# A change to a kernel

A Trainium2 kernel in raw Bass. Each change is traced through the code before it is run; then its result is given, and at the end why.

## The inputs

From the reference program:

~~~python
D_MODEL = 2048
BATCH = 1
SEQ = 256
DEPTH = 1
DEC_BATCH = 1
DEC_SEQ = 64
PAST_LEN = 256
CHUNK = 64
M_HEADS = 8
M_DK = 128
M_DV = 128
F_BIAS = 3.0
A_HEADS = 8
A_KV = 2
A_DH = 128
I_HEADS = 8
I_DH = 64
TOPK_MAX = 256
Q_BLOCK = 128
N_MEM = 256
C_HEADS = 4
C_DH = 256
N_BRANCH = 3
BRANCH_W = 1024
D_FF = 5632
CONV_W = 3
ROPE_THETA = 500000.0
ROPE_FRAC = 4
EPS = 1e-6
NEG = -1e30
IN_SPLITS = (M_HEADS * M_DK, M_HEADS * M_DK, M_HEADS * M_DV, M_HEADS * M_DV, M_HEADS, M_HEADS,
             A_HEADS * A_DH, A_KV * A_DH, A_KV * A_DH, I_HEADS * I_DH, I_DH, I_HEADS,
             C_HEADS * C_DH, N_BRANCH * D_MODEL)
IN_WIDTH = sum(IN_SPLITS)
kernel_name = "hybrid_mlstm_dsa_memxattn_convffn_step"
_drawn_inputs = setup_inputs
def setup_inputs(seed: int = 0) -> dict:
    key = jax.random.key(seed)
    ks = jax.random.split(key, 28)
    f32 = jnp.float32
    def nrm(k, shape, scale=1.0):
        return jax.random.normal(k, shape, f32) * scale
    F2 = 2 * D_FF
    return {
        "x_prompt": nrm(ks[0], (BATCH, SEQ, D_MODEL)),
        "x_sample": nrm(ks[1], (DEC_BATCH, DEC_SEQ, D_MODEL)),
        "mem_prompt": nrm(ks[2], (BATCH, N_MEM, D_MODEL)),
        "cache_dsa_k": nrm(ks[3], (DEPTH, DEC_BATCH, PAST_LEN, A_KV, A_DH)),
        "cache_dsa_v": nrm(ks[4], (DEPTH, DEC_BATCH, PAST_LEN, A_KV, A_DH)),
        "cache_dsa_kidx": nrm(ks[5], (DEPTH, DEC_BATCH, PAST_LEN, I_DH)),
        "state_mlstm_C": nrm(ks[6], (DEPTH, DEC_BATCH, M_HEADS, M_DV, M_DK), M_DK ** -0.5),
        "state_mlstm_n": nrm(ks[7], (DEPTH, DEC_BATCH, M_HEADS, M_DK), M_DK ** -0.5),
        "state_mlstm_m": nrm(ks[8], (DEPTH, DEC_BATCH, M_HEADS)),
        "state_ffn_conv": nrm(ks[9], (DEPTH, DEC_BATCH, CONV_W - 1, F2)),
        "cache_mem_k": nrm(ks[10], (DEPTH, DEC_BATCH, N_MEM, C_HEADS, C_DH)),
        "cache_mem_v": nrm(ks[11], (DEPTH, DEC_BATCH, N_MEM, C_HEADS, C_DH)),
        "g_mix": 1.0 + nrm(ks[12], (DEPTH, D_MODEL), 0.05),
        "w_in": nrm(ks[13], (DEPTH, D_MODEL, IN_WIDTH), D_MODEL ** -0.5),
        "b_igate": nrm(ks[14], (DEPTH, M_HEADS), 0.1),
        "b_fgate": F_BIAS + nrm(ks[15], (DEPTH, M_HEADS), 0.5),
        "w_branch": nrm(ks[16], (DEPTH, N_BRANCH, BRANCH_W, D_MODEL), BRANCH_W ** -0.5),
        "w_out": nrm(ks[17], (DEPTH, D_MODEL, D_MODEL), D_MODEL ** -0.5),
        "g_mem": 1.0 + nrm(ks[18], (DEPTH, D_MODEL), 0.05),
        "w_mem_kv": nrm(ks[19], (DEPTH, D_MODEL, 2 * C_HEADS * C_DH), D_MODEL ** -0.5),
        "g_ffn": 1.0 + nrm(ks[20], (DEPTH, D_MODEL), 0.05),
        "w_up": nrm(ks[21], (DEPTH, D_MODEL, F2), D_MODEL ** -0.5),
        "conv_w": nrm(ks[22], (DEPTH, CONV_W, F2), CONV_W ** -0.5),
        "conv_b": nrm(ks[23], (DEPTH, F2), 0.02),
        "w_down": nrm(ks[24], (DEPTH, D_FF, D_MODEL), D_FF ** -0.5),
        "g_final": 1.0 + nrm(ks[25], (D_MODEL,), 0.05),
    }
def setup_inputs(seed=0):
    import zlib
    import numpy as np
    out = dict(_drawn_inputs(seed))
    spreads = {}
    factors = {'conv_b': 4.487}
    for name, (base, spread) in spreads.items():
        noise = np.random.default_rng([zlib.crc32(name.encode()), seed]).standard_normal(out[name].shape)
        drawn = base * np.exp(spread * noise) if base else spread * noise
        out[name] = __import__('jax').numpy.asarray(drawn.astype(out[name].dtype))
    for name, factor in factors.items():
        out[name] = (out[name] * factor).astype(out[name].dtype)
    return out
~~~

## The kernel

This version passes the check below. Parts that the changes do not touch are left out, as marked.

~~~python
from contextlib import ExitStack, contextmanager
import numpy as np
import concourse.bass as bass
from concourse import mybir
F32 = mybir.dt.float32
F32R = mybir.dt.float32r
ACT = mybir.ActivationFunctionType
ALU = mybir.AluOpType
AX = mybir.AxisListType
ds = bass.ds
P = 128
D = 2048
TP, TS = 256, 64
T = TP + TS
PAST = 256
SS = PAST + TS
CH = 64
NCH = T // CH
KT = D // P
# ... lines 20 to 24 left out
GT = FT // GROUPS
# ... lines 26 to 40 left out
UK = 8
# ... lines 42 to 53 left out
KEYS = P + TP
# ... lines 55 to 74 left out
SWAP64 = [(n + 8) % 16 if n < 16 else n for n in range(32)]
# ... lines 76 to 96 left out
class Steps:
    def __init__(self, eng, sem):
        self.eng, self.sem, self.n, self.base = eng, sem, 0, 0
    def did(self, ins):
        ins.then_inc(self.sem, 1)
        self.n += 1
    def settle(self):
        self.eng.wait_ge(self.sem, self.base + self.n)
# ... lines 105 to 134 left out
def layer(nc, a, o):
    with ExitStack() as ctx:
# ... lines 137 to 146 left out
        def at(name, off, shape, dt=F32):
# ... lines 148 to 163 left out
        bhi = [at(f"branch_hi{n}", r, [8, T], F32R) for n, r in enumerate((R_BA, R_BB, R_BC))]
        blo = [at(f"branch_lo{n}", r + 8 * T * 4, [8, T], F32R) for n, r in enumerate((R_BA, R_BB, R_BC))]
        K = at("shape_consts", R_K, [CW])
# ... lines 167 to 197 left out
        cq_all = wc("c_q_features", [2, 2, T + CH])
# ... lines 199 to 203 left out
        kTp = wb("kT_prompt", [2, TP])
        kTs = wb("kT_sample", [2, SS])
        vnp = wb("v_prompt", [2, 256])
        vns = wb("v_new", [256])
        cvB = wb("cache_v", [2, 256])
        iw = wb("index_weights", [3, IH])
# ... lines 210 to 218 stand in the diff
        rls = rb("relu_sample", [2, SS])
# ... lines 220 to 225 stand in the diff
        g_i, g_f, g_1, lf = (ra(n, [T]) for n in ("gate_i", "gate_f", "gate_tmp", "log_f"))
        mrow, arow, zrow = ra("m_rows", [T]), ra("ig_minus_b", [T]), ra("zeros", [T])
        wa = Region(R_W, R_WB)
        a_all = wa("a_features", [2, 4, T + CH])
        a_buf = a_all[:, :, :, 0:T]
        DE = wa("decays", [2, XW])
        kw = wa("k_weighted", [3, P])
        vt = wa("v_tokens", [3, P + 4])
        SD = wa("scores_decayed", [KEYS + P])
# ... lines 235 to 240 left out
        qp = wp("q_prompt", [2, 2, TP])
        qs = wp("q_sample", [2, 2, TS])
        qsh = wp("q_swapped", [T])
        wq = Region(R_W, R_W + 4 * 4 * T)
        pp = wq("probs_prompt", [2, KEYS])
        ps = wq("probs_sample", [3 * P])
        q_st = wq("q_stats", [3, 5])
        wt = Region(R_W + 2 * 4 * 4 * (T + CH), R_W + 2 * 4 * 4 * (T + CH) + 4 * (2 * KEYS + 3 * P))
        pTp = wt("probsT_prompt", [2, KEYS])
# ... lines 250 to 270 left out
        hgs = at("h_scaled_sample", R_BA + KT * TP * 4, [KT, TS])
        ytok = at("y_tokens", R_XN, [3, D])
        gates = nc.dram_tensor("gate_scratch", (MH, 2, XW), F32, kind="Internal").ap()
        psum = [ctx.enter_context(nc.psum_tensor(f"bank{n}", [P, 512], F32)) for n in range(8)]
        G, M = psum[0:2], psum[2:8]
        y_banks = M[0:5] + G
        K_BANKS = (M[4], M[5], M[2], M[3])
        def sem(name):
            return ctx.enter_context(nc.semaphore(name))
        tables_in, cache_in, gains_in, ident_in, rows_in = (sem(n) for n in ("tables_in", "cache_in", "gains_in", "identity_in",
                                                                             "rows_in"))
        mem_in, x_in = [sem(f"mem_in{n}") for n in range(4)], [sem(f"x_in{n}") for n in range(4)]
        mem_first, raw_first, hi_first, lo_first = (sem(n + "_first") for n in ("mem", "raw", "w_hi", "w_lo"))
        raw_in = [sem(f"raw_in{n}") for n in range(RING)]
        w_hi, w_lo, w_used = sem("w_hi"), sem("w_lo"), sem("w_used")
        bank_read = [sem("bank_read0"), sem("bank_read1")]
        act_own, dve_own = sem("act_own"), sem("dve_own")
        sp_passed, pool_passed, dve_passed = (sem(n) for n in ("sp_passed", "pool_passed", "dve_passed"))
        mm_hi, mm_lo = (sem("mem_" + n) for n in ("hi", "lo"))
        t_ones, t_zero, t_sq, t_red, t_sum, t_tot, t_inv, t_dg, t_row, x_red, x_sum, p_own = (
            sem(n) for n in ("sqrt_ones", "zeros", "squares", "mem_square_parts", "mem_square_sums", "totals", "inverse_rms", "inverse_diagonal", "inverse_rows",
                             "x_square_parts", "x_square_sums", "pool_own"))
# ... lines 293 to 298 stand in the diff
        c_sc, c_nm, c_exp, c_pn, c_pt, c_pTa, c_pTd, c_pv, c_hi, c_lo = (sem("c_" + n) for n in (
            "scores", "negmax", "exp", "probs", "transposes", "pT_act", "pT_dve", "values", "hi", "lo"))
        b_vx, b_gx, b_v, b_if, b_iw, b_sw, b_rp, b_kio, b_vo = (
            sem("b_" + n) for n in ("v_transposed", "gates_transposed", "v_tokens", "if_rows",
                                    "index_w", "swapped", "roped", "k_out", "v_out"))
        i_lg, i_relu, i_acc = (sem("i_" + n) for n in ("logits", "relu", "score"))
        g_0, g_f8, g_l, g_a, g_X, g_xo, g_mo = (sem("g_" + n) for n in ("zeros", "f_rows", "ln", "ig_minus_b", "rows",
                                                                         "rows_out", "m_out"))
        a_dm, a_De, a_s0, a_vn, a_sd, a_tok, a_s1, a_dn, a_hn, a_hT, a_co, a_cn, a_ga, a_hi, a_lo, a_out = (
            sem("a_" + n) for n in ("masked", "decays", "scores", "v_tokens", "decayed", "values", "states", "denominators",
                                    "h_tokens", "h_turned", "C_prompt", "C_sample", "gated", "hi", "lo", "C_out"))
        g_e = sem("g_exp_minus_m")
        a_de, a_cs = ([sem(f"a_{n}{e}") for e in range(2)] for n in ("rows_in", "state_in"))
        r_own, q_sw, q_rope, q_sc, q_nm, q_exp, q_pn, q_pt, q_pT, q_pv, q_hi, q_lo = (
            sem("q_" + n) for n in ("rotating", "swapped", "roped", "scores", "negmax", "exp", "probs",
                                    "transposes", "pT", "values", "hi", "lo"))
        m_sum, m_hi, m_lo = (sem("m_" + n) for n in ("sum", "hi", "lo"))
        f_us, f_ext, f_c0, f_conv, f_th, f_y, f_hi, f_lo, f_rms = (
            sem("f_" + n) for n in ("state", "ext", "tap2", "conv", "tanh", "y", "hi", "lo", "rms"))
        h_sq, h_sum, h_hi, h_lo, h_g = (sem("h_" + n) for n in ("square", "square_sum", "hi", "lo", "scaled"))
        y_T, y_act, y_dve, y_out, u_out = (
            sem(n) for n in ("y_transposed", "y_tokens_act", "y_tokens_dve", "y_out", "u_out"))
# ... lines 321 to 323 left out
        def y_store(eng, n):
# ... lines 325 to 327 left out
            if u < 2:
                c = slice(half * (D // 2), (half + 1) * (D // 2))
# ... lines 330 to 337 left out
        def _(sp):
# ... lines 339 to 403 left out
            for g in range(GROUPS):
# ... lines 405 to 409 left out
                parts = ((0, UK * P), (UK * P, GT * P))
# ... lines 411 to 423 left out
            sp.wait_ge(b_kio, 48)
# ... lines 425 to 429 left out
        def _(pe):
            pe.sem_inc(w_used, RING)
            pe.sem_inc(c_pv, 2)
            def multiply(pl, t, units, n, m=P, parts=None, each=None, c0=0, between=None):
# ... lines 434 to 436 left out
                for un, (j, hi, lo, k0, nk) in enumerate(units):
                    if un and parts is not None:
                        pe.wait_ge(*parts)
# ... lines 440 to 479 left out
            def mm(out, lhsT, rhs, first=True, last=True):
                return pe.matmul(out, lhsT, rhs, start=first, stop=last)
            def square_sums(n, starts):
                pe.wait_ge(ident_in, 16)
                pe.wait_ge(x_sum if n else t_sum, 1)
                for u, t in enumerate(starts):
                    last = mm(M[n][:, u:u + 1], sq_sum[:, n, t:t + P], K[:, C_ONE:C_ONE + 1])
                last.then_inc(t_tot, 1)
            def inverse_rows(n, width):
                pe.wait_ge(t_dg, n + 1)
                mm(M[n][:, 0:width], K[:, C_ONE:C_ONE + P], diag[:, 0:width]).then_inc(t_row, 1)
            def c_scores(h):
# ... lines 492 to 495 left out
                for t in range(2):
                    for d in range(2):
                        mm(M[1][:, t * NMEM:(t + 1) * NMEM], cq[:, h % 2, d, t * P:t * P + P], kf[:, h, d, :], d == 0, d == 1)
                pe.wait_ge(c_pad, 1)
                for d in range(2):
                    last = mm(M[2][:, 0:NMEM], cq_all[:, h % 2, d, TP:TP + P], ckT[:, d, :], d == 0, d == 1)
# ... lines 502 to 510 left out
            def c_values(h):
# ... lines 512 to 516 left out
                for d in range(2):
                    b = M[3 + d]
                    for m in range(2):
                        mm(b[:, 0:TP], mv[:, h, m, d * P:d * P + P], c_pT[:, m, 0:TP], m == 0, m == 1)
                    for m in range(2):
                        last = mm(b[:, TP:T], cv[:, m, d * P:d * P + P], c_pT[:, m, TP:T], m == 0, m == 1)
# ... lines 523 to 528 left out
            for j, (kind, h, un) in enumerate(KV_UNITS):
# ... lines 530 to 550 left out
            for t in range(9):
                tile_x(pl, t, 2 * t, c0=CH if 1 <= t < 5 else 0)
                for name, h in C_SLOTS.get(2 * CHD + t, ()):
                    stages[name](h)
                if t == 4:
                    pe.wait_ge(c_lo, 2 * CHD + 2)
                    pe.wait_ge(cache_in, 64)
                    pe.wait_ge(b_if, 1)
                    for u in range(3):
                        n = P if u < 2 else TS
                        last = turn(M[2][0:n, u * 32:u * 32 + 32], ifw[0:32, u * P:u * P + n])
                    last.then_inc(b_gx, 1)
                if t == 5:
                    pe.wait_ge(g_a, 1)
                    for u in range(3):
                        n = P if u < 2 else TS
                        turn(M[1][0:n, 32 + u * MH:32 + u * MH + MH], mrow[0:MH, u * P:u * P + n])
                        last = turn(M[1][0:n, u * MH:u * MH + MH], arow[0:MH, u * P:u * P + n])
                    last.then_inc(b_gx, 1)
# ... lines 570 to 585 stand in the diff
                q, k, v = (a_all[:, e, n, :] for n in range(3))
                pe.wait_ge(a_pad, 1)
                pe.wait_ge(bank_read[pl.bank(1)], pl.bank_read(1))
                pe.wait_ge(bank_read[pl.bank(2)], pl.bank_read(2))
                pe.wait_ge(a_cs[e], i * 16 + 16)
                for s in range(3):
                    turn(M[0][:, s * P:s * P + P], k[:, s * P:s * P + P])
                mm(M[2][:, 0:TP], k[:, 0:P], q[:, 0:TP])
                mm(M[2][:, TP:KEYS], k[:, P:TP], q[:, P:TP])
                mm(M[2][:, KEYS:KEYS + P], k[:, TP:TP + P], q[:, TP:TP + P])
# ... lines 596 to 598 left out
            def a_values(h, e):
# ... lines 600 to 604 left out
                mm(out[0], SD[:, 0:P], v[0])
                mm(out[1], SD[:, P:TP], v[0], True, False)
                mm(out[1], SD[:, TP:KEYS], v[1], False, True)
                mm(out[2], SD[:, KEYS:KEYS + P], v[2], True, False)
                mm(out[2], qi[:, :], cs[:, e, 0:P + 1], False, True).then_inc(a_tok, 1)
                mm(M[3][:, 0:P + 1], w[0], v[0], True, False)
                mm(M[3][:, 0:P + 1], w[1], v[1], False, True)
                mm(M[3][:, P + 1:2 * P + 2], w[2], v[2]).then_inc(a_s1, 1)
# ... lines 613 to 619 left out
            for t in range(4):
                tile_x(pl, t, 2 * t)
                if t == 0:
# ... lines 623 to 627 left out
                    for j in range(2):
                        for u in range(2):
                            turn(M[0][:, u * 256 + j * P:u * 256 + j * P + P], vraw[:, j, u * P:u * P + P])
                        last = turn(M[1][0:TS, j * P:j * P + P], vraw[:, j, TP:T])
# ... lines 632 to 655 left out
            def q_scores(i):
# ... lines 657 to 660 left out
                for e in range(2):
                    q = qp[:, i % 2, e, :]
                    mm(M[e][:, 0:P], q[:, 0:P], kTp[:, j, 0:P])
                    mm(M[e][:, P:KEYS], q[:, P:TP], kTp[:, j, :])
                mm(M[2][:, 0:SS], qs[:, i % 2, :, :].rearrange("p e t -> p (e t)"), kTs[:, j, :]).then_inc(q_sc, 1)
# ... lines 666 to 678 left out
            def q_values(i):
# ... lines 680 to 687 left out
                mm(M[4][:, 0:P], vns[:, v], pTs[:, 2 * P:3 * P], False, True).then_inc(q_pv, 1)
# ... lines 689 to 722 left out
            with pe.Fori(0, KT // 2) as i:
                pl = place(U_O, T_O, i, 4, 2)
                for e in range(2):
                    multiply(pl, e, [(2 * e, mghi, mglo, 0, UK), (2 * e + 1, mghi, mglo, UK, UK)], T,
                             parts=(m_lo, KT + 1))
            pl = place(U_F, T_F)
            pe.wait_ge(h_lo, UK)
            def h_sums():
                pe.wait_ge(h_sum, KT + 1)
                mm(M[0][:, 0:T], K[:, C_ONE:C_ONE + P], hacc[:, 0:T]).then_inc(sums, 1)
# ... lines 733 to 786 left out
        def _(act):
# ... lines 788 to 796 left out
            def read_tile(pl, t, j, out, m=P, n=T, func=ACT.Copy, scale=1.0, bias=None):
# ... lines 798 to 800 left out
                act.activation(out, G[b][0:m, 0:n], func, scale=scale, **kw_).then_inc(bank_read[b], 1)
# ... lines 802 to 884 left out
            def relus(n):
                for e in range(2):
                    act.wait_ge(i_lg, 4 * n + e + 1)
                    if n:
                        act.wait_ge(i_acc, 6 * (n - 1) + 2 * e + 2)
                    act.activation(rlp[:, e, :], M[3 + e][:, 0:KEYS], ACT.Relu, scale=0.125).then_inc(i_relu, 1)
                for e in range(2):
                    act.wait_ge(i_lg, 4 * n + e + 3)
                    if n:
                        act.wait_ge(i_acc, 6 * (n - 1) + e + 5)
                    act.activation(rls[0:TS, e, :], M[(5, 0)[e]][0:TS, 0:SS], ACT.Relu, scale=0.125).then_inc(i_relu, 1)
            pl = place(U_B, T_B)
            for t in range(9):
# ... lines 898 to 901 left out
                if 1 <= t < 5:
                    act.copy(iqT[:, t - 1, CH:T], G[b][:, CH:T]).then_inc(bank_read[b], 1)
                elif 5 <= t < 7:
                    act.copy(kTp[:, t - 5, :], G[b][:, 0:TP])
                    act.copy(kTs[:, t - 5, PAST:SS], G[b][:, TP:T]).then_inc(bank_read[b], 1)
# ... lines 907 to 920 left out
                if t == 7:
                    act.wait_ge(b_iw, 2)
                    act.activation(ecol[:, 0:2, :], M[1][:, 32:32 + 2 * MH].rearrange("p (u c) -> p u c", u=2), ACT.Exp, scale=-1.0)
                    act.activation(ecol[0:TS, 2, :], M[1][0:TS, 32 + 2 * MH:32 + 3 * MH], ACT.Exp, scale=-1.0).then_inc(g_e, 1)
# ... lines 925 to 950 left out
            def a_head(pl, h, e, lo, stored):
                for t in range(4):
                    split(pl, 2 * t, 2 * t + 1)
                    if t == 0:
                        if h is not None:
                            a_exps(h, 1 - e)
                        if lo is not None:
                            act.wait_ge(a_lo, lo)
# ... lines 959 to 961 left out
                        else:
# ... lines 963 to 966 left out
                            act.copy(vns[0:TS, :], M[1][0:TS, 0:256]).then_inc(b_v, 1)
# ... lines 968 to 1007 left out
            act.wait_ge(b_kio, 48)
            for t in range(AH):
# ... lines 1010 to 1019 left out
                act.copy(qs[:, i % 2, e, :], G[b][:, TP:T]).then_inc(bank_read[b], 1)
# ... lines 1021 to 1133 left out
        def _(dve):
# ... lines 1135 to 1146 left out
            def read_tile(pl, t, j, out, m=P, n=T):
                dve.wait_ge(w_used, pl.through(j))
                b = pl.bank(t)
                dve.tensor_copy(out, G[b][0:m, 0:n]).then_inc(bank_read[b], 1)
            def lo_part(out, x, hi, done):
                dve.tensor_tensor(out, x, f32(hi), ALU.subtract).then_inc(done, 1)
            def rms(which, n, total, v):
                dve.tensor_scalar(v[:, 0, 0:n], total, 1.0 / D, EPS, ALU.mult, ALU.add).then_inc(variances, 1)
# ... lines 1155 to 1167 left out
            def square_part(n):
# ... lines 1169 to 1172 left out
                dve.tensor_tensor(sq_part[:, n, 0:NMEM], x[:, 0:NMEM], x[:, NMEM:512], ALU.add).then_inc(t_red, 1)
            def square_sum():
# ... lines 1175 to 1177 left out
                dve.tensor_tensor(sq_sum[:, 0, 0:NMEM], sq_part[:, 0, 0:NMEM], sq_part[:, 1, 0:NMEM], ALU.add).then_inc(t_sum, 1)
# ... lines 1179 to 1197 left out
            def k_features(h):
                dve.wait_ge(w_used, pl.through(KV_LAST["k", h]))
                for e in range(2):
                    last = dve.tensor_tensor(kf[:, h, e, :], K_BANKS[h][:, e * NMEM:e * NMEM + NMEM], minv[:, :], ALU.mult)
                last.then_inc(c_kf, 1)
            def x_scaled(q):
                if q >= 2:
                    dve.wait_ge(n_lo, q - 1)
                for k in (2 * q, 2 * q + 1):
                    last = dve.scalar_tensor_tensor(xsc[:, q % 2, k % 2, :], xT[:, k, :], gcols[:, 0, k:k + 1], inv[:, :],
# ... lines 1208 to 1242 left out
            after = {0: (lambda: square_part(0),), 1: (lambda: mem_los(2), lambda: mem_los(3)), 2: (lambda: square_part(1),),
# ... lines 1244 to 1247 left out
                     19: (lambda: inverse_columns(1, (P, P, TS)),), 20: (lambda: k_features(2),),
# ... lines 1249 to 1267 left out
            def m_rows():
                dve.wait_ge(g_l, 1)
                dve.wait_ge(g_0, 1)
                own.did(dve.scalar_tensor_tensor(lf[0:MH, :], g_f[0:MH, :], 0.0, g_1[0:MH, :], ALU.min, ALU.subtract))
                own.settle()
                own.did(dve.tensor_tensor_scan(mrow[0:MH, 0:TP], lf[0:MH, 0:TP], g_i[0:MH, 0:TP], 0.0, ALU.add, ALU.max))
                own.did(dve.tensor_tensor_scan(mrow[0:MH, TP:T], lf[0:MH, TP:T], g_i[0:MH, TP:T], mcol[0:MH, 0:1],
                                               ALU.add, ALU.max))
            parts = ((0, X_0, 0, TP), (1, X_0 + CH, CH, TP), (0, X_2, P, TP), (1, X_2 + CH, P + CH, TP), (0, X_4, TP, T))
            def b_rows():
                for half, x, t0, t1 in parts:
                    own.did(dve.tensor_tensor_scan(xr[0:MH, half, x:x + t1 - t0], lf[0:MH, t0:t1], zrow[0:MH, t0:t1],
                                                   0.0, ALU.add, ALU.add))
                own.settle()
            def a_rows():
                for half, x, t0, t1 in parts:
                    last = dve.tensor_tensor(arow[0:MH, t0:t0 + CH], g_i[0:MH, t0:t0 + CH], xr[0:MH, half, x:x + CH],
                                             ALU.subtract)
                own.did(last)
# ... lines 1287 to 1289 left out
                for half in range(2):
                    own.did(dve.scalar_tensor_tensor(xr[0:MH, half, X_I:XW], xr[0:MH, 0, X_4:X_E], mcol[0:MH, 0:1],
                                                     mrow[0:MH, TP:T], ALU.add, ALU.subtract))
                own.settle()
            def x_rows():
                for half, x, t0, t1 in parts:
                    y = xr[0:MH, half, x:x + t1 - t0]
                    last = dve.tensor_tensor(y, y, mrow[0:MH, t0:t1], ALU.subtract)
                last.then_inc(g_X, 1)
            score = [msk[0:P, 0:P], msk[0:P, P:KEYS], msk[0:TS, KEYS:KEYS + SS]]
            def accs(n):
                for e in range(2):
                    h = 2 * n + e
                    dve.wait_ge(i_relu, 4 * n + e + 1)
                    for u, keys in enumerate((slice(0, P), slice(P, KEYS))):
# ... lines 1305 to 1307 left out
                        else:
                            dve.wait_ge(i_acc, 6 * n + 2 * e + u - (1 if e else 3))
                            dve.scalar_tensor_tensor(score[u], rlp[:, e, keys], w, score[u],
                                                     ALU.mult, ALU.add).then_inc(i_acc, 1)
                for e in range(2):
                    h = 2 * n + e
                    dve.wait_ge(i_relu, 4 * n + e + 3)
                    w = iw[0:TS, 2, h:h + 1]
                    if h == 0:
                        dve.tensor_scalar(score[2], rls[0:TS, e, :], w, None, ALU.mult).then_inc(i_acc, 1)
                    else:
                        dve.wait_ge(i_acc, 6 * n + 5 if e else 6 * n)
                        dve.scalar_tensor_tensor(score[2], rls[0:TS, e, :], w, score[2],
                                                 ALU.mult, ALU.add).then_inc(i_acc, 1)
            def swap(n, out, in_, mask):
                if n >= 2:
                    dve.wait_ge(b_rp, n - 1)
                for dst, src in zip(out, in_):
                    last = dve.stream_shuffle(dst, src, mask)
                last.then_inc(b_sw, 1)
            pl = place(U_B, T_B)
            for t in range(9):
                split(pl, 2 * t, 2 * t + 1)
                b = pl.bank(t)
                if t == 0:
                    dve.wait_ge(w_used, pl.through(1))
                    own.did(dve.tensor_copy(ifw[0:32, :], G[b][0:32, 0:T]))
                    dve.tensor_copy(ki2[64:P, :], G[b][64:P, 0:T])
                    own.did(dve.tensor_copy(ki2[0:64, :], G[b][64:P, 0:T]))
                    own.settle()
                    dve.sem_inc(bank_read[b], 1)
                    dve.sem_inc(b_if, 1)
                    dve.stream_shuffle(fsh[0:32, :], ifw[0:32, :], SHIFT8).then_inc(g_f8, 1)
                    swap(0, [rt[:, 0, :]], [ki2[:, :]], SWAP64)
                for name, h in C_SLOTS.get(2 * CHD + t, ()):
                    stages[name](h)
                if 2 <= t < 6:
                    n = t - 2
# ... lines 1346 to 1351 stand in the diff
                if t == 4:
                    a_rows()
                if t == 5:
                    dve.wait_ge(b_gx, 1)
                    dve.tensor_scalar(iw[:, 0:2, :], M[2][:, 0:64].rearrange("p (u c) -> p u c", u=2)[:, :, 16:24],
                                      IH ** -0.5, None, ALU.mult)
                    own.did(dve.tensor_scalar(iw[0:TS, 2, :], M[2][0:TS, 80:88], IH ** -0.5, None, ALU.mult))
# ... lines 1359 to 1361 left out
                if t == 6:
                    dve.wait_ge(b_gx, 2)
                    dve.tensor_copy(acol[:, 0:2, :], M[1][:, 0:2 * MH].rearrange("p (u c) -> p u c", u=2))
                    dve.tensor_copy(acol[0:TS, 2, :], M[1][0:TS, 2 * MH:3 * MH]).then_inc(b_iw, 1)
                if 6 <= t < 8:
                    j = t - 6
                    r = rt[0:32, (j + 5) % 2, :]
                    dve.wait_ge(bank_read[pl.bank(j + 5)], pl.bank_read(j + 5))
                    swap(j + 5, [r[:, 0:TP], r[:, TP:T]], [kTp[0:32, j, :], kTs[0:32, j, PAST:SS]], SWAP128)
# ... lines 1371 to 1374 left out
            def select(*us):
                for u in us:
                    own.did(dve.max(top8[0:P if u < 2 else TS, u, :], score[u]))
                own.settle()
                dve.sem_inc(dve_passed, 1)
                for u in us:
                    own.did(dve.match_replace(score[u], top8[0:P if u < 2 else TS, u, :], score[u], TAKEN))
                own.settle()
            def a_mask(i, e):
                tri = K[:, C_TRI:C_TRI + P]
                dve.wait_ge(a_de[e], i * 32 + 32)
                dve.tensor_tensor(DE[:, e, 0:P], DE[:, e, 0:P], tri, ALU.add)
                dve.tensor_tensor(DE[:, e, X_2:X_4], DE[:, e, X_2:X_4], tri, ALU.add)
                dve.tensor_tensor(DE[0:TS, e, X_4:X_E], DE[0:TS, e, X_4:X_E], tri[0:TS, 0:TS], ALU.add).then_inc(a_dm, 1)
            def a_decay(h, e):
                dve.wait_ge(a_s0, h + 1)
                dve.wait_ge(a_De, h + 1)
                dve.tensor_tensor(SD[:, 0:KEYS], M[2][:, 0:KEYS], DE[:, e, 0:KEYS], ALU.mult)
                dve.tensor_tensor(SD[:, KEYS:X_E], M[2][:, KEYS:X_E], DE[:, e, X_4:X_E], ALU.mult)
# ... lines 1394 to 1396 left out
                dve.tensor_tensor(qi[:, 0:CH], a_buf[:, e, 0, TP:T], DE[:, e, X_I:XW], ALU.mult).then_inc(a_sd, 1)
            def a_combine(h, e, stored):
# ... lines 1399 to 1401 left out
                d2 = M[4][0:TS, 3 * P + 2:3 * P + 3]
                dve.scalar_tensor_tensor(den[:, 0:2], d, -1.0, ecol[:, 0:2, ds(h, 1)].rearrange("p u o -> p (u o)"), ALU.mult, ALU.max)
                own.did(dve.scalar_tensor_tensor(den[0:TS, 2:3], d2, -1.0, ecol[0:TS, 2, ds(h, 1)], ALU.mult, ALU.max))
                own.settle()
                dve.tensor_tensor(den[:, 0:2], den[:, 0:2], d, ALU.max)
                own.did(dve.tensor_tensor(den[0:TS, 2:3], den[0:TS, 2:3], d2, ALU.max))
                own.settle()
                dve.reciprocal(den[:, 4:6], den[:, 0:2])
                dve.reciprocal(den[0:TS, 6:7], den[0:TS, 2:3]).then_inc(a_dn, 1)
# ... lines 1411 to 1414 left out
                dve.scalar_tensor_tensor(co[:, 1, 0:P + 1], cs[:, e, 0:P + 1], dec, M[3][:, P + 1:2 * P + 2], ALU.mult, ALU.add)\
                   .then_inc(a_cn, 1)
            def a_gated(h, e):
                dve.wait_ge(a_hT, h + 1)
                dve.scalar_tensor_tensor(ga[:, :], a_buf[:, e, 3, :], 1.0, M[5][:, 0:T], ALU.add, ALU.mult).then_inc(a_ga, 1)
# ... lines 1420 to 1423 left out
            def a_head(pl, i, h, e, rounds, stored):
                before = None if isinstance(h, int) and h == 0 else h - 1
                for t in range(4):
# ... lines 1427 to 1429 left out
                    if t == 1:
                        dve.wait_ge(w_used, pl.through(3))
                        dve.tensor_scalar(a_buf[:, e, 1, :], G[pl.bank(1)][:, 0:T], P ** -0.5, None, ALU.mult)\
# ... lines 1433 to 1449 left out
            every = (0, 1, 2)
# ... lines 1451 to 1474 left out
            def q_probs(i):
# ... lines 1476 to 1482 left out
                dve.tensor_scalar(ps[:, 0:SS], ps[:, 0:SS], q_st[:, 0, 4:5], None, ALU.mult).then_inc(q_pn, 1)
            def q_los(i):
                dve.wait_ge(q_hi, i + 1)
                lo, hi = blo[1][:, 2 * i:2 * i + 2, :], f32(bhi[1][:, 2 * i:2 * i + 2, :])
# ... lines 1487 to 1490 left out
            for t in range(AH):
# ... lines 1492 to 1499 left out
                dve.stream_shuffle(qsh[0:32, TP:T], qs[0:32, i % 2, e, :], SWAP128).then_inc(q_sw, 1)
# ... lines 1501 to 1511 left out
            def merge_tiles(i, stages):
                pl = place(U_G, T_G, i, 36, 24)
                for n in range(4):
# ... lines 1515 to 1519 left out
                    for m, b in enumerate(BRANCHES):
# ... lines 1521 to 1528 left out
                        dve.scalar_tensor_tensor(gtmp[:, :] if m else acc[:, :], th[:, b, :], 1.0, G[bank][:, 0:T],
                                                 ALU.add, ALU.mult).then_inc(bank_read[bank], 1)
                        dve.wait_ge(bank_read[bank], pl.bank_read(t))
                        if m:
                            add = dve.tensor_tensor(acc[:, :], acc[:, :], gtmp[:, :], ALU.add)
# ... lines 1534 to 1536 left out
                            else:
                                add.then_inc(m_sum, 1)
# ... lines 1539 to 1546 left out
            def add_h(pl, e, k, j=None):
                dve.wait_ge(w_used, pl.through(2 * e + 1 if j is None else j))
                b = pl.bank(e)
                dve.tensor_tensor(hT[:, k, :], hT[:, k, :], G[b][:, 0:T], ALU.add).then_inc(bank_read[b], 1)
            def add_square(squared, summed):
                dve.wait_ge(h_sq, squared)
                dve.wait_ge(h_sum, summed)
                dve.tensor_tensor(hacc[:, 0:T], hacc[:, 0:T], h2[:, :], ALU.add).then_inc(h_sum, 1)
            dve.memset(hacc[:, :], 0.0).then_inc(h_sum, 1)
            def out_pair(i, there):
                pl = place(U_O, T_O, i, 4, 2)
                def parts(e):
# ... lines 1559 to 1574 left out
            def taps(e, pair, col, pl):
# ... lines 1576 to 1579 left out
                dve.tensor_tensor(ext[:, e, TP + 4:E2], G[b][:, TP:T], fnv[:, 2, TP:T], ALU.mult).then_inc(bank_read[b], 1)
# ... lines 1581 to 1657 left out
            dve.tensor_copy(fnv[TS:P, 2, 2:3], fnv[0:TS, 2, 2:3]).then_inc(f_rms, 1)
# ... lines 1659 to 1666 left out
        def _(pool):
# ... lines 1668 to 1684 left out
            def x_square_part(c):
                pool.wait_ge(t_sq, c + 5)
                x = sq[:, c % 2, :, :].rearrange("p k t -> p (k t)")
                pool.tensor_tensor(x[:, 0:2 * T], x[:, 0:2 * T], x[:, 2 * T:4 * T], ALU.add).then_inc(p_own, 1)
# ... lines 1689 to 1691 left out
                pool.tensor_tensor(sq_part[:, c % 2, :], x[:, 0:T], x[:, T:2 * T], ALU.add).then_inc(x_red, 1)
                pool.wait_ge(x_red, c + 1)
                if c:
                    out = sq_sum[:, 1, :] if c == 3 else sq_part[:, c % 2, :]
                    pool.tensor_tensor(out, sq_part[:, 0, :], sq_part[:, 1, :], ALU.add).then_inc(x_sum if c == 3 else p_own, 1)
# ... lines 1697 to 1707 left out
            pool.memset(cq_all[:, :, :, T:T + CH], 0.0).then_inc(c_pad, 1)
            k_load(0)
            v_load(0)
            pool.dma_start(cvB[:, :, :], a["cache_dsa_v"][0, 0].rearrange("(u p) j d -> p u (j d)", p=P)).then_inc(cache_in, 16)
            pool.dma_start(kTs[:, :, 0:PAST], a["cache_dsa_kT"]).then_inc(cache_in, 16)
            for h in range(2, CHD):
                k_store(h)
                v_store(h)
# ... lines 1716 to 1723 stand in the diff
            pool.memset(zrow[0:MH, :], 0.0)
            pool.memset(xr[0:MH, :, :], 0.0)
            pool.memset(iqT[:, :, 0:CH], 0.0).then_inc(g_0, 1)
            pool.wait_ge(tables_in, 16)
            cos64, sin64 = K[:, C_COS64:C_COS64 + T], K[:, C_SIN64:C_SIN64 + T]
            cos128, sin128 = K[0:32, C_COS128:C_COS128 + T], K[0:32, C_SIN128:C_SIN128 + T]
            def rope(n, swapped, parts, cos, sin, done):
                own = 2 * n + 2
                pool.tensor_tensor(swapped, swapped, sin, ALU.mult).then_inc(r_own, 1)
                for x, lo, hi in parts:
                    last = pool.tensor_tensor(x, x, cos[:, lo:hi], ALU.mult)
                last.then_inc(r_own, 1)
                pool.wait_ge(r_own, own)
                for x, lo, hi in parts:
                    last = pool.tensor_tensor(x, x, swapped[:, lo:hi], ALU.add)
                last.then_inc(done, 1)
            pool.wait_ge(b_sw, 1)
            rope(0, rt[:, 0, :], [(ki2[:, :], 0, T)], cos64, sin64, b_rp)
            for n in range(4):
                pool.wait_ge(b_sw, n + 2)
                rope(n + 1, rt[:, (n + 1) % 2, CH:T], [(iqT[:, n, CH:T], 0, T - CH)], cos64[:, CH:T], sin64[:, CH:T], b_rp)
            pool.wait_ge(g_X, 1)
            pool.dma_start(gates[:, :, :], xr[0:MH, :, :]).then_inc(g_xo, 16)
            pool.dma_start(o["p_m"][0].rearrange("o h -> h o"), mrow[0:MH, TP - 1:TP]).then_inc(g_mo, 16)
            pool.dma_start(o["s_m"][0].rearrange("o h -> h o"), mrow[0:MH, T - 1:T]).then_inc(g_mo, 16)
            for j in range(2):
                pool.wait_ge(b_sw, j + 6)
                r = rt[0:32, (j + 5) % 2, :]
                rope(j + 5, r, [(kTp[0:32, j, :], 0, TP), (kTs[0:32, j, PAST:SS], TP, T)], cos128, sin128, b_rp)
            def store(dst_p, dst_s, src_p, src_s, done):
                pool.dma_start(dst_p.rearrange("(u p) n -> p u n", p=P), src_p).then_inc(done, 16)
                pool.dma_start(dst_s, src_s).then_inc(done, 16)
            def a_load(h, e):
                for half in range(2):
                    pool.dma_start(DE[half * 64:half * 64 + 64, e, :],
                                   gates[ds(h, 1), half, :].broadcast_to([64, XW])).then_inc(a_de[e], 16)
                pool.dma_start(cs[:, e, 0:P + 1], a["C_state_T"][h]).then_inc(a_cs[e], 16)
            def a_store(h):
# ... lines 1762 to 1769 left out
            pool.memset(SD[:, X_E:KEYS + P], 0.0)
            pool.memset(qi[:, CH:P], 0.0)
            pool.memset(hn[:, 2, :], 0.0)
            pool.memset(a_all[:, :, 0:3, T:T + CH], 0.0).then_inc(a_pad, 1)
            pool.wait_ge(g_xo, 16)
            for e in range(2):
                a_load(e, e)
            pool.wait_ge(b_v, 1)
            store(o["p_v"][0, 0].rearrange("t j d -> t (j d)"), o["s_v"][0, 0].rearrange("t j d -> t (j d)"),
                  vnp[:, :, :], vns[0:TS, :], b_vo)
# ... lines 1780 to 1786 stand in the diff
                    a_load(i * 2 + (e + 2), e)
            a_store(MH - 2)
            for t in range(AH):
                i, e = t // 2, t % 2
                if t == 2:
                    a_store(MH - 1)
                pool.wait_ge(q_sw, t + 1)
                rope(7 + t, qsh[0:32, :], [(qp[0:32, i % 2, e, :], 0, TP), (qs[0:32, i % 2, e, :], TP, T)],
                     cos128, sin128, q_rope)
            pool.wait_ge(f_us, 2 * FT + 1)
            pool.dma_start(o["conv"], ustate[:, :, :].rearrange("p j f -> p (j f)")).then_inc(u_out, 16)
OUTS = {"y_prompt": (1, TP, D), "y_sample": (P, D // 2), "p_k": (P, 2, TP), "p_v": (1, 1, TP, 2, 128), "kidx": (64, T),
        "p_C": (MH, P, P + 1), "p_m": (1, 1, MH), "conv": (P, 8 * FT),
        "p_mem_k": (CHD, P, 2 * NMEM), "p_mem_v": (CHD, P, 2 * 256), "s_k": (P, 2, TS), "s_v": (1, 1, TS, 2, 128),
        "s_C": (MH, P, P + 1), "s_m": (1, 1, MH)}
def column_tiles(w, starts):
    x = np.stack([w[:, c:c + P] for c in starts]).reshape(len(starts), 2, UK, P, P)
    return x.transpose(0, 1, 3, 2, 4).reshape(2 * len(starts), P, UK * P)
# ... lines 1805 to 1807 left out
def lay_out(x):
# ... lines 1809 to 1824 left out
    return {
# ... lines 1826 to 1841 left out
        "cache_dsa_kidxT": x["cache_dsa_kidx"][0, 0].T, "C_state_T": np.concatenate([x["state_mlstm_C"][0, 0].transpose(0, 2, 1), x["state_mlstm_n"][0, 0][:, :, None]], axis=2),
        "tables": shape_tables()}
def returned(r):
    k = {n: r[n].transpose(2, 1, 0)[None, None] for n in ("p_k", "s_k")}
    c = {n: r[n][:, :, 0:P].transpose(0, 2, 1)[None, None] for n in ("p_C", "s_C")}
    ki = r["kidx"].T
# ... lines 1848 to 1850 left out
    y_sample = r["y_sample"].reshape(2, TS, KT // 2, P).transpose(1, 2, 0, 3).reshape(1, TS, D)
# ... lines 1852 to 1866 left out
~~~

## The check

Each version is built for the chip and then run in the instruction-level simulator with its race detector on. The run must end, and the outputs must be finite and agree with the reference within bounds. A version can fail by a data race, a semaphore race, a deadlock, NaN or inf, wrong values, a read of memory that it has not written, or a refusal by the build. The simulator fills memory that was never written with NaN and refuses most reads of bytes that still belong to an earlier tile.

## Change 1, to the kernel above

~~~diff
--- before.py
+++ after.py
@@ -210,9 +210,10 @@
         acol = wb("ig_minus_b_cols", [3, MH])
         msk = wb("mask_bias", [KEYS + SS])
         rb = Region(R_BB, R_K)
-        iqT = rb("index_qT", [4, T])
-        ki2 = rb("index_kT", [T])
-        kic = rb("index_kT_cache", [PAST])
+        iq_all = rb("index_qT", [4 * T + CH])
+        iqT = iq_all[:, 0:4 * T].rearrange("p (n t) -> p n t", n=4)
+        kz = rb("index_kT_halves", [2, T])
+        kic = rb("index_kT_cache_halves", [2, PAST])
         c_p = at("c_probs", rb.off, [3, NMEM])
         rlp = rb("relu_prompt", [2, KEYS])
         c_pT = at("c_probsT", rb.off, [2, T])
@@ -220,6 +221,7 @@
         xr = rb("gate_rows", [2, XW])
         ra = Region(R_BA, R_BB)
         vraw = ra("vT_raw", [2, T])
+        ki2 = ra("index_kT", [T])
         ifw = ra("if_iw_raw", [T])
         fsh = ra("f_shifted", [T])
         rt = ra("rope_swapped", [2, T])
@@ -293,6 +295,7 @@
         sums, variances, roots = sem("sums"), sem("variances"), sem("roots")
         n_x, n_hi, n_lo = sem("norm_x"), sem("norm_hi"), sem("norm_lo")
         c_pad, a_pad = sem("c_q_padding"), sem("a_padding")
+        i_zero, i_kz = sem("index_zeros"), sem("index_k_halves")
         hT_in, hT_rest = sem("hT_in"), sem("hT_rest")
         c_kf, c_ck, c_cv, c_mvn, c_ko, c_vo = (sem("c_" + n) for n in (
             "k_features", "cache_k", "cache_v", "v_tokens", "k_out", "v_out"))
@@ -570,16 +573,16 @@
                 if t >= 5:
                     n = t - 5
                     pe.wait_ge(b_rp, n + 2)
+                    pe.wait_ge(i_kz, 1)
                     if n:
                         pe.wait_ge(i_relu, 4 * n)
                     for e in range(2):
-                        q = 64 * e
-                        mm(M[3 + e][:, 0:P], iqT[q:q + 64, n, 0:P], ki2[q:q + 64, 0:P])
-                        mm(M[3 + e][:, P:KEYS], iqT[q:q + 64, n, P:TP], ki2[q:q + 64, 0:TP]).then_inc(i_lg, 1)
+                        mm(M[3 + e][:, 0:P], iqT[:, n, 0:P], kz[:, e, 0:P])
+                        mm(M[3 + e][:, P:KEYS], iqT[:, n, P:TP], kz[:, e, 0:TP]).then_inc(i_lg, 1)
                     for e in range(2):
-                        q, b = 64 * e, M[(5, 0)[e]]
-                        mm(b[0:TS, 0:PAST], iqT[q:q + 64, n, TP:T], kic[q:q + 64, :])
-                        mm(b[0:TS, PAST:SS], iqT[q:q + 64, n, TP:T], ki2[q:q + 64, TP:T]).then_inc(i_lg, 1)
+                        b, q = M[(5, 0)[e]], iq_all[:, n * T + TP:n * T + TP + P]
+                        mm(b[:, 0:PAST], q, kic[:, e, :])
+                        mm(b[:, PAST:SS], q, kz[:, e, TP:T]).then_inc(i_lg, 1)
             def head(i, e):
                 return place(U_A + 8 * e, T_A + 4 * e, i, 16, 8)
             def a_scores(pl, i, e):
@@ -1346,6 +1349,10 @@
                     dve.wait_ge(bank_read[pl.bank(n + 1)], pl.bank_read(n + 1))
                     swap(n + 1, [rt[:, (n + 1) % 2, CH:T]], [iqT[:, n, CH:T]], SWAP64)
                 if t == 2:
+                    dve.wait_ge(b_rp, 1)
+                    dve.wait_ge(i_zero, 1)
+                    dve.tensor_copy(kz[0:64, 0, :], ki2[0:64, :])
+                    dve.tensor_copy(kz[64:P, 1, :], ki2[64:P, :]).then_inc(i_kz, 1)
                     m_rows()
                 if t == 3:
                     b_rows()
@@ -1716,8 +1723,12 @@
             plc = place(U_C, T_C)
             pool.wait_ge(c_mvn, CHD)
             pool.wait_ge(c_kf, CHD)
+            pool.memset(kz[:, :, :], 0.0)
+            pool.memset(iq_all[:, 4 * T:4 * T + CH], 0.0)
+            pool.memset(kic[:, :, :], 0.0).then_inc(i_zero, 1)
+            pool.wait_ge(i_zero, 1)
             for n in range(2):
-                pool.dma_start(kic[64 * n:64 * n + 64, :], a["cache_dsa_kidxT"]).then_inc(cache_in, 16)
+                pool.dma_start(kic[64 * n:64 * n + 64, n, :], a["cache_dsa_kidxT"]).then_inc(cache_in, 16)
             for h in range(1, CHD):
                 k_load(h)
                 v_load(h)
@@ -1780,7 +1791,7 @@
             pool.wait_ge(b_rp, 7)
             pool.dma_start(o["p_k"], kTp[:, :, :]).then_inc(b_kio, 16)
             pool.dma_start(o["s_k"], kTs[:, :, PAST:SS]).then_inc(b_kio, 16)
-            pool.dma_start(o["kidx"], ki2[0:64, :]).then_inc(b_kio, 16)
+            pool.dma_start(o["kidx"], kz[0:64, 0, :]).then_inc(b_kio, 16)
             with pool.Fori(0, MH // 2 - 1) as i:
                 for e in range(2):
                     a_store(i * 2 + e)
~~~

### Trace

1. Hunks, in order.
   - Region `rb`: `iqT` becomes a view of `iq_all` [4T+CH]; `ki2` leaves; `kz` [2,T] enters; `kic` grows to [2,PAST]. `c_p`, `rlp`, `c_pT`, `rls`, `xr` shift.
   - Region `ra`: `ki2` [T] enters after `vraw`; later tensors shift by 320 floats.
   - Two new semaphores, `i_zero` and `i_kz`.
   - PE, t >= 5: a wait on `i_kz`; matmuls over 128 rows; M[5] and M[0] written on 128 partitions instead of 64.
   - DVE, t == 2: waits on `b_rp` and `i_zero`, then two copies into `kz`.
   - Pool: three memsets, an increment and a wait before the `kic` loads, whose destination gains index n.
   - Pool: `kidx` is stored from `kz[0:64, 0, :]`.

2. Space in `rb`, in floats: `iq_all` 0 to 1344, `kz` to 1984, `kic` to 2496, `rlp`/`c_p` (768) to 3264, `rls`/`c_pT` (640) to 3904, then `xr`. `SD[:, KEYS:X_E]` takes `DE[.., X_4:X_E]`, and `qi[:, 0:CH]` takes `X_I:XW`, 64 wide. With X_E = 448 and X_I = X_E, XW is 512 and `xr` 1024, ending at 4928 floats = 19712 bytes. Branch B's hi and lo at R_BB need 2·8·320·4 = 20480 bytes, so 19712 lies inside those. The addresses R_K and XW are in left-out lines; these sums point to a fit.

3. Space in `ra`: 640+320+320+320+640+1280+960 = 4480 floats = 17920 bytes, against 20480 for branch A's hi and lo. It fits if R_BB follows those. `mrow` moves from 3200 to 3520, the slot of a later head in `blo[0]`, so the later overwrite comes no earlier than before. `ki2` at 640 is last read at DVE t == 2, before the A heads write `bhi[0]`.

4. Does the widened query read run out or touch unwritten bytes? The slice is `n * T + TP` to `+P`: n=0 gives 256 to 384, n=1 gives 576 to 704, n=3 gives 1216 to 1344, exactly the tail. For n < 3 the extra 64 columns are `iqT[:, n+1, 0:64]`, zeroed by `pool.memset(iqT[:, :, 0:CH], 0.0).then_inc(g_0, 1)`. Pool issues that before every rope, and PE waits `b_rp, n + 2`. The same memset already feeds `iqT[:, n, 0:P]`. For n=3 the tail is zeroed before `i_zero`, which DVE awaits before `i_kz`. Closed.

5. Could rope n+1 or a shuffle be writing those 64 columns while PE reads them? Ropes and ACT copies use `CH:T` only, so bytes 0:CH of the next n are untouched. No race here.

6. Who fills `kz`? Pool zeroes it all; DVE waits `i_zero` 1, which comes with the third memset. Each Q7 core runs its share in order, so completion of the third on all cores covers the first two. DVE then writes rows 0:64 of slot 0 and 64:128 of slot 1; the other halves stay zero. The second copy carries `i_kz`; the Trainium skill's VectorE page says VectorE's queue and pipe take one operation after another, the next starting after the previous drains unless it is not held. For these two copies input and output change quadrant from 0 to 2, so the second is held and starts only when the first has finished. Every read is of defined bytes.

7. Is `ki2` final when copied? The DVE wait `b_rp, 1` is met by rope 0, whose last op adds into `ki2` and carries `done`. No other `b_rp` increment comes earlier. A trip: DVE t=0 writes `ki2`, raises `b_sw` to 1; Pool ropes, `b_rp` = 1; DVE t=2 copies.

8. Can DVE at t=2 block Pool for ever? Pool must pass the load loops, the memsets with `g_0`, `tables_in` and `b_sw, 1`. `m_rows()` at the same t=2 already has `dve.wait_ge(g_0, 1)`, so everything before `g_0` was already needed there. What follows needs only the tables, `b_sw` from t=0 and Pool's own `r_own` = 2. The new Pool wait on `i_zero` is met by its own preceding memset. No cycle.

9. The cache halves: both loads wait `i_zero`, so zeroing precedes the DMA writes. Load n lands in rows 64n of slot n. `cache_in` still gets 2·16 plus 16 plus 16 = 64, PE's wait at t=4. Rows of the other half are zero.

10. Values: for e=0 rows 64:128 contribute finite query times zero; for e=1 rows 0:64 do. Each logit equals the former 64-row sum. In M[3+e] the shapes are 128 by 128 and 128 by 256; in M[5] and M[0] 256 and 64 columns, 320 in a 512-column bank. Each matmul has start and last, so clearing bits over the bank loses nothing, as the PSUM page says data stay.

11. Do the added quadrants 2 and 3 of M[5] and M[0] meet another engine? ACT reads only `[0:TS]`. Before n=0, `pe.wait_ge(c_lo, 2 * CHD + 2)` at t=4 ends the C stage; later n waits `i_relu, 4 * n`. The next users in the A stage sit partly in left-out lines, but PE alone produces those rows and its writes land in issue order. No collision appears.

12. Are the new memsets early onto earlier tenants of R_BB? They run after `c_mvn` and `c_kf` reach CHD, the guard the `kic` load already used. The bytes are wider now (1280 to 2496 instead of 1600 to 1856); the earlier tenants are in left-out lines. `c_p` begins at 2496 and does not overlap.

13. The `kidx` store: Pool has waited `b_sw` up to 7, and the swaps from t=3 follow the `kz` copies on DVE. `i_kz` is not named, yet the DVE's in-order, drained pipe puts the copies first. `b_kio` 48 still guards the later write of branch B. Semaphores: two more, with the printed lists near 150, below the 256 on the core, of which some are reserved.

14. Weighing: the riskiest new access is PE's read of `kz` together with the 128-column query, closed by `pe.wait_ge(i_kz, 1)` behind `dve.wait_ge(i_zero, 1)` and `dve.wait_ge(b_rp, 1)`. What remains open is the region limit and the earlier tenants of R_BB, neither shown to fail. The forecast is a pass.

Verdict before the run: it passes the check (chance of passing: 85 in 100).

### Result

The version passed the check. It also gave the right result on a Trainium2 chip.

## Why change 1 passed

A near version failed with a data race:

~~~text
RaceCondition: Serialization hazard (Pool instruction with Q7 core 0 writing SBUF partitions 64-79 then Pool instruction with Q7 core 4 writing SBUF partitions 64-79): the earlier instruction is Pool instruction #42 and engine Pool is only synchronized with Pool instructions through #21 when the current instruction issues; two Q7 cores both reading, or both writing, the same 16 SBUF partitions at the same time can corrupt data and hang the Pool engine (seen on trn2 hardware). Make the Pool engine wait for the earlier instruction's completion before it issues the current one.
Earlier instruction:
[cut]
~~~

From that version to this one (the hunks that bear on the fault; 8 others are left out):

~~~diff
--- before.py
+++ after.py
@@ -1347,4 +1350,8 @@
                     swap(n + 1, [rt[:, (n + 1) % 2, CH:T]], [iqT[:, n, CH:T]], SWAP64)
                 if t == 2:
+                    dve.wait_ge(b_rp, 1)
+                    dve.wait_ge(i_zero, 1)
+                    dve.tensor_copy(kz[0:64, 0, :], ki2[0:64, :])
+                    dve.tensor_copy(kz[64:P, 1, :], ki2[64:P, :]).then_inc(i_kz, 1)
                     m_rows()
                 if t == 3:
@@ -1717,4 +1724,8 @@
             pool.wait_ge(c_mvn, CHD)
             pool.wait_ge(c_kf, CHD)
+            pool.memset(kz[:, :, :], 0.0)
+            pool.memset(iq_all[:, 4 * T:4 * T + CH], 0.0)
+            pool.memset(kic[:, :, :], 0.0).then_inc(i_zero, 1)
+            pool.wait_ge(i_zero, 1)
             for n in range(2):
                 pool.dma_start(kic[64 * n:64 * n + 64, n, :], a["cache_dsa_kidxT"]).then_inc(cache_in, 16)
@@ -1724,9 +1735,4 @@
             pool.memset(zrow[0:MH, :], 0.0)
             pool.memset(xr[0:MH, :, :], 0.0)
-            pool.memset(kic[64:P, 0, :], 0.0)
-            pool.memset(kic[0:64, 1, :], 0.0)
-            pool.memset(ki2[64:P, 0, :], 0.0)
-            pool.memset(ki2[0:64, 1, :], 0.0)
-            pool.memset(iq_all[:, 4 * T:4 * T + CH], 0.0)
             pool.memset(iqT[:, :, 0:CH], 0.0).then_inc(g_0, 1)
             pool.wait_ge(tables_in, 16)
@@ -1736,17 +1742,16 @@
                 own = 2 * n + 2
                 pool.tensor_tensor(swapped, swapped, sin, ALU.mult).then_inc(r_own, 1)
-                for x, rows, lo, hi in parts:
-                    last = pool.tensor_tensor(x, x, cos[rows, lo:hi], ALU.mult)
+                for x, lo, hi in parts:
+                    last = pool.tensor_tensor(x, x, cos[:, lo:hi], ALU.mult)
                 last.then_inc(r_own, 1)
                 pool.wait_ge(r_own, own)
-                for x, rows, lo, hi in parts:
-                    last = pool.tensor_tensor(x, x, swapped[rows, lo:hi], ALU.add)
+                for x, lo, hi in parts:
+                    last = pool.tensor_tensor(x, x, swapped[:, lo:hi], ALU.add)
                 last.then_inc(done, 1)
             pool.wait_ge(b_sw, 1)
-            halves, every = (slice(0, 64), slice(64, P)), slice(None)
-            rope(0, rt[:, 0, :], [(ki2[r, e, :], r, 0, T) for e, r in enumerate(halves)], cos64, sin64, b_rp)
+            rope(0, rt[:, 0, :], [(ki2[:, :], 0, T)], cos64, sin64, b_rp)
             for n in range(4):
                 pool.wait_ge(b_sw, n + 2)
-                rope(n + 1, rt[:, (n + 1) % 2, CH:T], [(iqT[:, n, CH:T], every, 0, T - CH)], cos64[:, CH:T], sin64[:, CH:T], b_rp)
+                rope(n + 1, rt[:, (n + 1) % 2, CH:T], [(iqT[:, n, CH:T], 0, T - CH)], cos64[:, CH:T], sin64[:, CH:T], b_rp)
             pool.wait_ge(g_X, 1)
             pool.dma_start(gates[:, :, :], xr[0:MH, :, :]).then_inc(g_xo, 16)
~~~

The weak point is which Q7 core writes which partitions on Pool. As the message's "core 0 writing SBUF partitions 64-79" shows, cores are counted from the operand's start partition, and consecutive Pool instructions are no barrier between cores (GPSIMD page). An operand starting at 64 gives partitions 64-79 to core 0, while one starting at 0 gives them to core 4.

The near version had `pool.memset(kic[64:P, 0, :], 0.0)` and `pool.memset(ki2[64:P, 0, :], 0.0)`, then `pool.memset(iq_all[:, 4 * T:4 * T + CH], 0.0)`, with no wait between. That matches "core 0 writing SBUF partitions 64-79 then ... core 4". The likely pair is one of those two and the `iq_all` memset: the message as printed names no operands. A rope pair fits less well, since `pool.wait_ge(r_own, own)` would have synchronized Pool more recently than #21.

Here `pool.memset(kz[:, :, :], 0.0)`, the `iq_all` memset and `pool.memset(kic[:, :, :], 0.0).then_inc(i_zero, 1)` all start at 0, and `rope` takes the whole `ki2[:, :]`, so core k keeps the same partitions throughout. Splitting into halves moved to VectorE, in `dve.tensor_copy(kz[64:P, 1, :], ki2[64:P, :])`, behind `i_zero` and `b_rp`. The `kic` loads, one of which starts at row 64, are DMAs behind `pool.wait_ge(i_zero, 1)`.

The trace in hindsight. Step 6 came closest: "Each Q7 core runs its share in order" holds across the three memsets; that all start at partition 0, so that no two cores write the same 16 partitions, it left unsaid. The trace never asked how Pool's start partitions map to cores, and step 14 called the PE read of `kz` the riskiest access.

Step 13's "in-order, drained pipe puts the copies first" rests on Pool's `b_sw` waits, whose increments sit on swaps that follow the copies on DVE, and not on DRAIN, which the VectorE page denies is a visibility fence. The quadrant change from 64 back to 0 in `m_rows` also holds the next instruction until the copies finish, but the order does not need it.

Recounted sums agree: 19712 and 17920 bytes against 20480, `cache_in` 64, slices ending at 1344. Steps 2, 11 and 12 rested on left-out lines (region bounds, later bank users, earlier tenants); the pass shows no failure there.

To carry over. When a change adds Pool compute instructions on part of the partitions, compare their start partitions with those of neighbouring Pool instructions: different starts can put two Q7 cores on the same 16 partitions unless Pool waits for the earlier one's completion.
